# A change to a kernel

A Trainium2 kernel in raw Bass. Each change is traced through the code before it is run; then its result is given, and at the end why.

## The inputs

From the reference program:

~~~python
D_MODEL = 1024
BATCH = 1
SEQ = 2048
DEPTH = 2
DEC_BATCH = 8
DEC_SEQ = 4
PAST_LEN = 4096
PAGE_SIZE = 128
N_MIXERS = 2
N_A = (DEPTH + 1) // 2
N_B = DEPTH // 2
D_PLE = 256
EPS = 1e-6
D_RNN = D_MODEL
N_LRU_BLOCKS = 8
LRU_BLOCK = D_RNN // N_LRU_BLOCKS
CONV_W = 4
LRU_C = 8.0
HEAD_DIM = 64
N_HEADS = D_MODEL // HEAD_DIM
N_KV = N_HEADS // 4
GROUP = N_HEADS // N_KV
Q_W = N_HEADS * HEAD_DIM
KV_W = N_KV * HEAD_DIM
D_ATT = Q_W
WINDOW = 128
BLOCK = 128
ALIBI_MAX = 8.0
NEG_INF = -1e30
kernel_name = 'hybrid_rglru_swa_sink_decoder_step'
_drawn_inputs = setup_inputs
def setup_inputs(seed: int = 0) -> dict:
    key = jax.random.key(seed)
    ks = jax.random.split(key, 26)
    def nrm(k, shape, scale):
        return jax.random.normal(k, shape, jnp.float32) * scale
    a0 = jax.random.uniform(ks[20], (N_A, D_RNN), jnp.float32, 0.9, 0.999)
    s0 = a0 ** (1.0 / LRU_C)
    return {
        'x_prompt': nrm(ks[0], (BATCH, SEQ, D_MODEL), 1.0),
        'x_sample': nrm(ks[1], (DEC_BATCH, DEC_SEQ, D_MODEL), 1.0),
        'p_prompt': nrm(ks[2], (DEPTH, BATCH, SEQ, D_PLE), 1.0),
        'p_sample': nrm(ks[3], (DEPTH, DEC_BATCH, DEC_SEQ, D_PLE), 1.0),
        'state_lru_h': nrm(ks[4], (N_A, DEC_BATCH, D_RNN), 0.5),
        'state_conv': nrm(ks[5], (N_A, DEC_BATCH, CONV_W - 1, D_RNN), 1.0),
        'cache_k': nrm(ks[6], (N_B, DEC_BATCH, WINDOW, N_KV, HEAD_DIM), 1.0),
        'cache_v': nrm(ks[7], (N_B, DEC_BATCH, WINDOW, N_KV, HEAD_DIM), 1.0),
        'norm_g': 1.0 + nrm(ks[8], (DEPTH, D_MODEL), 0.02),
        'final_norm_g': 1.0 + nrm(ks[9], (D_MODEL,), 0.02),
        'ple_norm_g': 1.0 + nrm(ks[10], (DEPTH, D_MODEL), 0.02),
        'w_ple_gate': nrm(ks[11], (DEPTH, D_MODEL, D_MODEL), D_MODEL ** -0.5),
        'w_ple_proj': nrm(ks[12], (DEPTH, D_PLE, D_MODEL), D_PLE ** -0.5),
        'w_in_a': nrm(ks[13], (N_A, D_MODEL, 2 * D_RNN), D_MODEL ** -0.5),
        'conv_w_a': nrm(ks[14], (N_A, CONV_W, D_RNN), CONV_W ** -0.5),
        'conv_b_a': nrm(ks[15], (N_A, D_RNN), 0.01),
        'w_rgate': nrm(ks[16], (N_A, N_LRU_BLOCKS, LRU_BLOCK, LRU_BLOCK), LRU_BLOCK ** -0.5),
        'b_rgate': nrm(ks[17], (N_A, D_RNN), 0.01),
        'w_igate': nrm(ks[18], (N_A, N_LRU_BLOCKS, LRU_BLOCK, LRU_BLOCK), LRU_BLOCK ** -0.5),
        'b_igate': nrm(ks[19], (N_A, D_RNN), 0.01),
        'lru_lambda': jnp.log(s0) - jnp.log1p(-s0),
        'w_out_a': nrm(ks[21], (N_A, D_RNN, D_MODEL), D_RNN ** -0.5),
        'w_in_b': nrm(ks[22], (N_B, D_MODEL, Q_W + 2 * KV_W + D_ATT), D_MODEL ** -0.5),
        'sinks': nrm(ks[23], (N_B, N_HEADS), 0.5),
        'w_out_b': nrm(ks[24], (N_B, D_ATT, D_MODEL), D_ATT ** -0.5),
    }
def setup_inputs(seed=0):
    import zlib
    import numpy as np
    out = dict(_drawn_inputs(seed))
    spreads = {}
    factors = {'final_norm_g': 8.11, 'ple_norm_g': 29.313, 'b_rgate': 8.0, 'b_igate': 8.0, 'sinks': 7.054}
    for name, (base, spread) in spreads.items():
        noise = np.random.default_rng([zlib.crc32(name.encode()), seed]).standard_normal(out[name].shape)
        drawn = base * np.exp(spread * noise) if base else spread * noise
        out[name] = jnp.asarray(drawn.astype(out[name].dtype))
    for name, factor in factors.items():
        out[name] = (out[name] * factor).astype(out[name].dtype)
    return out
~~~

## The kernel

This version passes the check below. Parts that the changes do not touch are left out, as marked.

~~~python
from contextlib import ExitStack
import concourse.bass as bass
from concourse import mybir
F32 = mybir.dt.float32
F32R = mybir.dt.float32r
ALU = mybir.AluOpType
ACT = mybir.ActivationFunctionType
AX_X = mybir.AxisListType.X
D = 1024
KT = D // 128
SEQ = 2048
GROUPS = 4
TP = SEQ // GROUPS
NSEQ, ST = 8, 4
SG = NSEQ // GROUPS
TS = SG * ST
T = TP + TS
C = T // 2
TB = C - TS
TAPS = 4
PREV = TAPS - 1
SEG = PREV + ST
PAD = 2
FLAT = TP + PAD + SG * SEG
XBW = FLAT + PREV
S0 = TP + PAD
NH, HD, NKV = 16, 64, 4
WIN = 128
BLK = 128
NB = TP // BLK
NU = NB * NKV
SW = WIN + ST
EPS = 1e-6
MASKED = 1e33
ORDER = [("X", 0), ("X", 1), ("X", 2)]
# ... lines 36 to 47 left out
G1 = len(ORDER)
ORDER += [("g", m) for m in range(KT)]
O1 = len(ORDER)
ORDER += [("o", m) for m in range(KT)]
Z1 = len(ORDER)
for _m in range(KT):
# ... lines 54 to 61 stand in the diff
_turn = 0
for _b in ORDER:
# ... lines 64 to 75 left out
V_G0, V_G1, V_P0, V_P1, V_FIN = 0, 8, 16, 24, 32
V_CW, V_CB, V_BR, V_BI, V_LAM, V_SINK, V_SINKS = 40, 72, 80, 88, 96, 104, 120
# ... lines 78 to 84 stand in the diff
        self.per, self.head, self.step = per, head, step
    def at(self, g, n):
        if isinstance(g, tuple):
            g, n = g[0], n + g[1] * self.per
        assert (isinstance(g, int) and g) or self.head + n > 0
        return g * (self.per * self.step) + (self.head + n) * self.step
def build(nc, A):
    ctx = ExitStack()
    with ctx:
# ... lines 94 to 97 left out
        def sb(name, shape, dt=F32):
            n = 4
            for s in shape:
                n *= s
            off = place[0]
            place[0] += (n + 31) // 32 * 32
            return sb_at(name, shape, dt, off)
        H = sb("resid", [KT, T])
        a_at = place[0]
        Ahi = sb("a_hi", [KT, T], F32R)
        Alo = sb("a_lo", [KT, T], F32R)
        Bhi = sb("b_hi", [KT, T], F32R)
        Blo = sb("b_lo", [KT, T], F32R)
        Q = sb_at("q", [KT, T], F32, a_at)
        LR = sb("lru_or_o", [4, FLAT])
# ... lines 113 to 118 left out
        VN = sb_at("vs_new", [SG, NKV * HD], F32, p_at + 8 * 2 * SG * SW + 4 * SG * NKV * HD)
# ... lines 120 to 123 left out
        WRI = sb("w_ri", [2 * KT, 128])
# ... lines 125 to 134 left out
        SC = sb_at("scores", [3, 4, 2 * BLK], F32, t_at)
        PT = sb_at("probs_t", [2, 4 * BLK], F32, t_at + 12288)
        VT = sb_at("v_t", [2, T], F32, t_at)
        PS_ = sb_at("p_stage", [2, T], F32, t_at)
# ... lines 139 to 145 stand in the diff
        ACC = sb("square_sum", [T])
        ACCN = sb("square_sum_in0", [T])
        DIST = sb("dist", [2 * BLK])
# ... lines 149 to 151 left out
        ONE = sb("ones", [128])
        VEC = sb("vec", [NVEC])
# ... lines 154 to 156 left out
        OS = sb("os", [KT, TS])
# ... lines 158 to 169 left out
        PSUM = ctx.enter_context(nc.psum_tensor("psum", [128, 8, 512], F32))
# ... lines 171 to 174 left out
        def samples(ap):
            return ap.rearrange("p (s t) -> p s t", t=ST)
        def segments(ap):
            return ap.rearrange("p (s w) -> p s w", w=SEG)
        def stage(name, per, head=0, step=1):
            return Stage(nc, ctx, name, per, head, step)
# ... lines 181 to 184 left out
        w_in = [stage(f"w_in{i}", NBLK // STAGE, step=16) for i in range(STAGE)]
# ... lines 186 to 200 left out
        hi = {o: stage(o + "_hi", KT) for o in ops}
        lo = {o: stage(o + "_lo", KT) for o in ops}
        p_hi, p_lo = stage("p_hi_done", 2), stage("p_lo_done", 2)
        norms = ("in0", "fin", "pl0", "in1", "pl1")
        squared = {o: stage("sq_" + o, KT) for o in norms}
# ... lines 206 to 211 stand in the diff
        ri_done = stage("ri_done", KT)
# ... lines 213 to 216 left out
        lru_done = stage("lru_done", KT)
        tanh_done = stage("tanh_done", 4 * KT)
        y_val = {o: stage(o + "_val", KT) for o in ("y0", "y1")}
# ... lines 220 to 226 left out
        p_ready = stage("p_ready", NU + 1)
        t_done = stage("t_done", NU + 1)
# ... lines 229 to 234 stand in the diff
        act_chain = stage("act_chain", ACT_CHAIN)
        block = ctx.enter_context(nc.Block())
        @block.sync
        def _(sp):
            def load_weights(g, j):
                if not (isinstance(g, int) and j < STAGE):
                    sp.wait_ge(w_lo.sem, w_lo.at(g, j - STAGE + 1))
                c, s = j % NBLK, j % STAGE
                if is_small(c):
                    n = KT * (ORDER[c][0] == "p") + ORDER[c][1]
                    sp.dma_start(WS[:, s, 0:2, :], A["w_small"][n]).then_inc(w_in[s].sem, 16)
                else:
                    n = sum(not is_small(x) for x in range(c))
                    sp.dma_start(WS[:, s, :, :], A["w_big"][n]).then_inc(w_in[s].sem, 16)
# ... lines 249 to 257 left out
            def load_x(g, k, group):
                if k >= 2 or not isinstance(g, int):
                    sp.wait_ge(lo["in0"].sem, lo["in0"].at(g, k - 1))
                sp.dma_start(XS[:, k % 2, :], group_of(A["x"], group)[:, k, :]).then_inc(x_in[k % 2].sem, 16)
            load_x(0, 0, 0)
            load_x(0, 1, 0)
# ... lines 264 to 277 stand in the diff
                    if c == 11:
# ... lines 279 to 306 left out
                        sp.dma_start(vo[WIN - ST:], VN[0:ST]).then_inc(kv_out.sem, 16)
# ... lines 308 to 315 stand in the diff
            sp.dma_start(A["h_out"], HC[:]).then_inc(end_out.sem, 16)
            sp.dma_start(A["conv_out"], CC[:]).then_inc(end_out.sem, 16)
            sp.dma_start(A["k_out"], K[:, :, 0:BLK]).then_inc(end_out.sem, 16)
            sp.dma_start(A["v_out"], V[:, 0, :]).then_inc(end_out.sem, 16)
            sp.wait_ge(end_out.sem, 5 * 16)
# ... lines 321 to 328 stand in the diff
                n = 2 if is_small(j) else KT
                pool.wait_ge(w_hi.sem, w_hi.at(g, j + 1))
                nc.gpsimd.tensor_tensor(WL[:, j % RING, 0:n, :], WS[:, j % STAGE, 0:n, :],
                                        WH[:, j % RING, 0:n, :].bitcast(F32), ALU.subtract).then_inc(w_lo.sem, 1)
            def add_square(g, o, k):
                acc = ACCN if o == "in0" else ACC
                slot = {"fin": 0, "in0": 1}.get(o, k % 2)
                pool.wait_ge(squared[o].sem, squared[o].at(g, k + 1))
# ... lines 337 to 368 stand in the diff
            def link(g, ins):
                chain[0] += 1
                ins.then_inc(act_chain.sem, 1)
                act.wait_ge(act_chain.sem, act_chain.at(g, chain[0]))
            def split_high(g, j):
                act.wait_ge(w_in[j % STAGE].sem, w_in[j % STAGE].at(g, j // STAGE + 1))
                if not (isinstance(g, int) and j < RING):
                    act.wait_ge(proj_done.sem, proj_done.at(g, j - RING + 1))
                n = 2 if is_small(j) else KT
                nc.scalar.activation(WH[:, j % RING, 0:n, :], WS[:, j % STAGE, 0:n, :], ACT.Copy).then_inc(w_hi.sem, 1)
# ... lines 379 to 385 left out
            def scaled_high(g, o, k, dst, src, col):
                nc.scalar.activation(dst, src, ACT.Copy, scale=VEC[:, col:col + 1]).then_inc(hi[o].sem, 1)
            def x_tile(g, k):
                act.wait_ge(x_in[k % 2].sem, x_in[k % 2].at(g, k // 2 + 1))
                square(g, "in0", k, XS[:, k % 2, :])
                scaled_high(g, "in0", k, Ahi[:, k, :], XS[:, k % 2, :], V_G0 + k)
            def root(g, n, banks, dst):
# ... lines 393 to 401 stand in the diff
                    act.wait_ge(lru_done.sem, lru_done.at(g, n))
# ... lines 403 to 410 left out
                link(g, nc.scalar.activation(AA[:], TR[:], ACT.Exp, scale=C1[:, 0, n:n + 1], bias=C1[:, 0, n:n + 1]))
                nc.scalar.activation(TR[:], AA[:], ACT.Square).then_inc(decay_done.sem, 1)
# ... lines 413 to 421 stand in the diff
                for i in range(4):
                    nc.scalar.activation(sc[:, i, 0:width], sc[:, i, 0:width], ACT.Exp, bias=NM[:, s, i:i + 1],
                                         accum_out=DEN[:, s, i:i + 1])
                nc.scalar.activation(ES[:, s, :], ES[:, s, :], ACT.Exp).then_inc(exp_done.sem, 1)
            act.wait_ge(consts_in.sem, 6 * 16)
            act.wait_ge(dve_setup.sem, 2)
# ... lines 428 to 455 stand in the diff
                        square(g, o, m, H[:, m, :])
                        scaled_high(g, o, m, dst[:, m, :], H[:, m, :], V_P + m)
                        if m == 6:
# ... lines 459 to 462 left out
                            nc.scalar.activation(Phi[:], PS_[:], ACT.Copy).then_inc(p_hi.sem, 1)
# ... lines 464 to 472 stand in the diff
                        scaled_high(g, "in1", m, Bhi[:, m, :], H[:, m, :], V_G1 + m)
                    if kind == "p":
                        act.wait_ge(h_new["fin"].sem, h_new["fin"].at(g, m + 1))
                        square(g, "fin", m, H[:, m, :])
                    if c in (Q1 + 1, Q1 + 2):
# ... lines 478 to 481 left out
                        nc.scalar.activation(VN[0:ST, :, t * 128:(t + 1) * 128],
# ... lines 483 to 514 stand in the diff
                                 bias=EPT[:, 0:1]).then_inc(root_done.sem, 1)
        @block.vector
        def _(dve):
            v = nc.vector
            chain = [0]
            def link(g, ins):
                chain[0] += 1
                ins.then_inc(dve_chain.sem, 1)
                dve.wait_ge(dve_chain.sem, dve_chain.at(g, chain[0]))
            def product(g, c):
                dve.wait_ge(proj_done.sem, proj_done.at(g, c + 1))
            def low(g, o, k, dst_lo, dst_hi, src, col):
# ... lines 527 to 545 stand in the diff
                v.tensor_tensor(xb[:, PREV + C:PREV + TP], PSUM[:, 2 * p + 1, 0:TB], RN[:, C:TP], ALU.mult)
                v.tensor_tensor(seg[:, :, PREV:], samples(PSUM[:, 2 * p + 1, TB:C]), samples(RN[:, TP:T]),
                                ALU.mult).then_inc(proj_free.sem, 1)
                dve.wait_ge(proj_free.sem, proj_free.at(g, AT["X", n] + 1))
# ... lines 550 to 561 left out
            def recur(g, n):
                dve.wait_ge(decay_done.sem, decay_done.at(g, n + 1))
                v.scalar_tensor_tensor(TR[:], TR[:], 1.0, TH[:], ALU.add, ALU.mult).then_inc(q2_done.sem, 1)
                dve.wait_ge(xc_done.sem, xc_done.at(g, n + 1))
                v.scalar_tensor_tensor(TI[:], TI[:], 1.0, XC[:, n % 2, :], ALU.add, ALU.mult)
                link(g, v.memset(segments(AA[:, S0:])[:, :, PREV - 1], 0.0))
# ... lines 568 to 573 stand in the diff
            def half_gate(g, c, slot, r):
# ... lines 575 to 583 stand in the diff
                product(g, c + 1)
                v.scalar_tensor_tensor(halves(GH[:, s, :]), halves(TG[:, s, :]), 1.0, pair(3), ALU.add,
                                       ALU.mult).then_inc(proj_free.sem, 1)
# ... lines 587 to 610 left out
            def divide(g, ev, sc, width):
# ... lines 612 to 614 left out
                link(g, v.reciprocal(DEN[:, s, :], DEN[:, s, :]))
# ... lines 616 to 626 stand in the diff
                ins.then_inc(dve_setup.sem, 1)
# ... lines 628 to 650 left out
            for n in range(FREE_HEAD):
# ... lines 652 to 657 stand in the diff
                link(g, v.memset(XB[:, :, PREV + TP:PREV + S0], 0.0))
                for c in range(NBLK):
# ... lines 660 to 685 stand in the diff
                    if kind in "Oo":
# ... lines 687 to 694 left out
                        if m == KT - 1:
# ... lines 696 to 698 left out
                            v.tensor_tensor(Plo[:], PS_[:], Phi[:].bitcast(F32), ALU.subtract).then_inc(p_lo.sem, 1)
                    if kind in "Zz":
                        i = (KT if kind == "Z" else 3 * KT) + m
                        if m == 0:
                            inverse(g, N_PL0 if kind == "Z" else N_PL1, R[:])
# ... lines 704 to 716 stand in the diff
                            dve.wait_ge(state_out.sem, state_out.at(g, 2))
# ... lines 718 to 727 left out
                    if kind == "q":
# ... lines 729 to 731 left out
                        if m == KT - 1:
                            dve.wait_ge(proj_free.sem, proj_free.at(g, c + 1))
                            for s in range(SG):
                                ins = v.tensor_copy(
                                    QS[:, s, :, 0:2 * ST].rearrange("p k (j t) -> p k j t", t=ST),
# ... lines 737 to 743 stand in the diff
                                        ALU.add).then_inc(s_read.sem, 1)
                        dve.wait_ge(s_read.sem, s_read.at(g, 1))
# ... lines 746 to 766 stand in the diff
                        v.tensor_copy(DIST0[:], DIST[:]).then_inc(carry_done.sem, 1)
                assert chain[0] == DVE_CHAIN, chain[0]
            chain[0] = 0
            dve.wait_ge(root_done.sem, root_done.at(GROUPS, 1))
            link(GROUPS, v.reciprocal(R[:], R[:]))
            for k in range(KT):
                final(GROUPS, k)
        @block.tensor
        def _(pe):
            def project(g, c, hi_t, lo_t, ready, k0=0, k1=None):
                nk = 2 if is_small(c) else KT
                k1 = nk if k1 is None else k1
# ... lines 779 to 782 left out
                for k in range(k0, k1):
                    if ready is not None:
                        pe.wait_ge(ready.sem, ready.at(g, k + 1))
                    for n, (w, x) in enumerate(((WH, hi_t), (WH, lo_t), (WL, hi_t))):
                        for a in range(2):
                            ins = nc.tensor.matmul(PSUM[:, 2 * p + a, 0:C], w[:, s, k, :], x[:, k, a * C:(a + 1) * C],
                                                   start=(k == 0 and n == 0), stop=(k == nk - 1 and n == 2))
                if k1 == nk:
# ... lines 791 to 797 stand in the diff
                ins.then_inc(ms_done.sem, 1)
            def final_sum(g):
                pe.wait_ge(added["fin"].sem, added["fin"].at(g, 0))
                pe.wait_ge(proj_free.sem, proj_free.at(g, 0))
                for a in range(2):
                    ins = nc.tensor.matmul(PSUM[:, 6 + a, 0:C], ONE[:], ACC[:, a * C:(a + 1) * C], start=True, stop=True)
                ins.then_inc(ms_done.sem, 1)
# ... lines 805 to 830 left out
            def unit_scores(g, u):
                kv, b = divmod(u, NB)
                pe.wait_ge(s_read.sem, s_read.at(g, u + 1))
                for j in range(2):
                    for par in range(2):
                        h0 = 64 * par
                        keys = K if key_half(kv, par) else KX
                        ins = nc.tensor.matmul(PSUM[:, 4 + par, j * 2 * BLK:(j + 1) * 2 * BLK],
                                               Q[h0:h0 + 64, 2 * kv + j, b * BLK:(b + 1) * BLK],
                                               keys[h0:h0 + 64, kv // 2, b * BLK:(b + 2) * BLK], start=True, stop=True)
                ins.then_inc(s_done.sem, 1)
# ... lines 842 to 862 left out
            def sample_scores(g):
                for kv in range(NKV):
                    for s in range(SG):
                        for par in range(2):
                            h0 = 64 * par
                            keys = KS if key_half(kv, par) else KSX
                            ins = nc.tensor.matmul(PSUM[32 * kv:32 * kv + 32, 4 + par, s * SW:(s + 1) * SW],
                                                   QS[h0:h0 + 64, s, kv, :], keys[h0:h0 + 64, kv // 2, s, :],
                                                   start=True, stop=True)
# ... lines 872 to 878 stand in the diff
                    ins = nc.tensor.matmul(PSUM[0:ST, 7, i * 128:(i + 1) * 128], ss[:, i * SW + WIN:(i + 1) * SW],
                                           IDN[:], start=True, stop=True)
                ins.then_inc(t_done.sem, 1)
            def sample_values(g):
# ... lines 883 to 885 left out
                for par in range(2):
                    for s in range(SG):
                        for kv in range(NKV):
# ... lines 889 to 892 left out
                            ins = nc.tensor.matmul(o, VN[0:ST, s, kv * HD:(kv + 1) * HD], PT[0:ST, 1, cols],
                                                   start=False, stop=True)
                ins.then_inc(o_done.sem, 1)
# ... lines 896 to 919 stand in the diff
                        project(g, c, Phi, Plo, None)
                    elif kind in "Zzkvq":
                        a, b, o = (Ahi, Alo, "pl0") if kind == "Z" else (Bhi, Blo, "pl1" if kind == "z" else "in1")
                        if c in (Z0, L1, Z1):
                            project(g, c, a, b, lo[o])
                            n = {Z0: N_PL0, L1: N_IN1, Z1: N_PL1}[c]
# ... lines 926 to 931 stand in the diff
                        turn_values(g, 1)
                    if c == G1 - 1:
                        project(g, G1, Bhi, Blo, None, 0, KT // 2)
                        pe.wait_ge(q_ready.sem, q_ready.at(g, 1))
# ... lines 936 to 955 stand in the diff
# ... lines 956 to 981 left out
    for kv in range(NKV):
# ... lines 983 to 1039 left out
~~~

## The check

Each version is built for the chip and then run in the instruction-level simulator with its race detector on. The run must end, and the outputs must be finite and agree with the reference within bounds. A version can fail by a data race, a semaphore race, a deadlock, NaN or inf, wrong values, a read of memory that it has not written, or a refusal by the build. The simulator fills memory that was never written with NaN and refuses most reads of bytes that still belong to an earlier tile.

## Change 1, to the kernel above

~~~diff
--- before.py
+++ after.py
@@ -54,8 +54,11 @@
     ORDER += [("z", _m), ("p", _m)]
 NBLK = len(ORDER)
 AT = {b: c for c, b in enumerate(ORDER)}
-RING, STAGE = 3, 2
+RING, STAGE = 4, 2
+AHEAD = RING - 1
 assert NBLK % RING == 0 and NBLK % STAGE == 0
+FILL = (KT - 2) * KT // NU
+WHOLE = {max(0, -(-KT * (j - 1) // FILL) - 1): j for j in range(1, KT)}
 RI_BEFORE = {2: 0, 3: 1}
 RI_BEFORE.update({2 * n: n for n in range(2, KT)})
 PAIR = []
@@ -78,7 +81,7 @@
 NVEC = 124
 N_IN0, N_FIN, N_PL0, N_IN1, N_PL1 = range(5)
 NORMS = 5
-DVE_CHAIN, ACT_CHAIN = 146, 8
+DVE_CHAIN, ACT_CHAIN = 129, 8
 class Stage:
     def __init__(self, nc, ctx, name, per, head=0, step=1):
         self.sem = ctx.enter_context(nc.semaphore(name))
@@ -139,7 +142,7 @@
         XS = sb_at("x_stage", [2, T], F32, t_at + 8 * T)
         assert 16384 <= place[0] - t_at and 16 * T <= place[0] - t_at
         GH = sb("gate_half", [2, T])
-        TG = sb("gate_tanh", [2, T])
+        TG = sb("gate_tanh", [3, T])
         R = sb("inv_rms", [T])
         RN = sb("inv_rms_in0", [T])
         SQ = sb("square", [2, T])
@@ -206,6 +209,7 @@
         added = {o: stage("add_" + o, KT - 1, head=int(o == "fin")) for o in norms}
         ms_done = stage("ms_done", NORMS)
         root_done = stage("root_done", NORMS)
+        rn_ready = stage("rn_ready", 1)
         h_new = {o: stage("h_" + o, KT) for o in ("in1", "fin")}
         y_fin = stage("y_fin", KT)
         xc_done = stage("xc_done", KT)
@@ -229,6 +233,7 @@
         pt_ready = stage("pt_ready", NU + 1)
         o_done = stage("o_done", NU + 1)
         o_read = stage("o_read", NU)
+        silu_done = stage("silu_done", 2 * KT)
         os_read = stage("os_read", 1)
         carry_done = stage("carry_done", 1)
         dve_chain = stage("dve_chain", DVE_CHAIN)
@@ -264,14 +269,16 @@
             for dst, src in ((VEC[:], A["vec"]), (DIST[:], A["dist"][0]), (DIST0[:], A["dist"][1]),
                              (TBS[:], A["bias_s"]), (IDN[:], A["ident"]), (WRI[:], A["w_ri"])):
                 sp.dma_start(dst, src).then_inc(consts_in.sem, 16)
-            load_weights(0, 0)
-            load_weights(0, 1)
+            for j in range(STAGE):
+                load_weights(0, j)
             sp.dma_start(H[:], A["x"][0]).then_inc(h_in.sem, 16)
             for k in range(2, KT):
                 load_x(0, k, 0)
+            for j in range(STAGE, AHEAD):
+                load_weights(0, j)
             with sp.Fori(0, GROUPS) as g:
                 for c in range(NBLK):
-                    load_weights(g, c + STAGE)
+                    load_weights(g, c + AHEAD)
                     if c == 0:
                         sp.dma_start(CST[:], group_of(A["conv_state"], g)).then_inc(state_in.sem, 16)
                         sp.dma_start(HST[:], group_of(A["h_state"], g)).then_inc(state_in.sem, 16)
@@ -308,8 +315,11 @@
                     if c == O1 + 4:
                         sp.wait_ge(proj_done.sem, proj_done.at(g, O1 + 1))
                         sp.dma_start(PS_[:], group_of(A["p1"], g)).then_inc(p_in.sem, 16)
-                    if c > Z1 and (c - Z1) % 2:
-                        load_x((g, 1), (c - Z1) // 2, g + 1)
+                    if c == O1 + 5:
+                        load_x((g, 1), 0, g + 1)
+                        load_x((g, 1), 1, g + 1)
+                    if c > Z1 and (c - Z1) % 2 and (c - Z1) // 2 + 2 < KT:
+                        load_x((g, 1), (c - Z1) // 2 + 2, g + 1)
             sp.wait_ge(y_fin.sem, y_fin.at(GROUPS, KT))
             sp.dma_start(A["y_out"][GROUPS], H[:]).then_inc(end_out.sem, 16)
             sp.wait_ge(carry_done.sem, carry_done.at(GROUPS, 0))
@@ -321,8 +331,8 @@
             sp.wait_ge(y_out.sem, y_out.at(GROUPS, 0))
             sp.wait_ge(state_out.sem, state_out.at(GROUPS, 0))
             sp.wait_ge(kv_out.sem, kv_out.at(GROUPS, 0))
-            for s in range(STAGE):
-                sp.wait_ge(w_in[s].sem, w_in[s].at(GROUPS, 1))
+            for j in range(AHEAD):
+                sp.wait_ge(w_in[j % STAGE].sem, w_in[j % STAGE].at(GROUPS, j // STAGE + 1))
         @block.gpsimd
         def _(pool):
             def split_low(g, j):
@@ -337,32 +347,68 @@
                 if k >= 2:
                     pool.wait_ge(added[o].sem, added[o].at(g, k - 1))
                 nc.gpsimd.tensor_tensor(acc[:], acc[:], SQ[:, slot, :], ALU.add).then_inc(added[o].sem, 1)
+            def y_value(g, o, i, t):
+                pool.wait_ge(silu_done.sem, silu_done.at(g, i + 1))
+                tg = TG[:, t % 3]
+                if o == "y0":
+                    nc.gpsimd.tensor_tensor(tg[:, 0:TP], tg[:, 0:TP], LR[:, t % 4, 0:TP], ALU.mult)
+                    ins = nc.gpsimd.tensor_tensor(samples(tg[:, TP:T]), samples(tg[:, TP:T]),
+                                                  segments(LR[:, t % 4, S0:])[:, :, PREV:], ALU.mult)
+                else:
+                    pool.wait_ge(o_read.sem, o_read.at(g, 4 * (t // 2) + NB))
+                    nc.gpsimd.tensor_tensor(tg[:, 0:TP], tg[:, 0:TP], LR[:, t % 4, 0:TP], ALU.mult)
+                    ins = nc.gpsimd.tensor_tensor(tg[:, TP:T], tg[:, TP:T], OS[:, t, :], ALU.mult)
+                ins.then_inc(y_val[o].sem, 1)
+            def y_low(g, o, t, dst_lo, dst_hi):
+                pool.wait_ge(hi[o].sem, hi[o].at(g, t + 1))
+                nc.gpsimd.tensor_tensor(dst_lo[:, t, :], TG[:, t % 3, :], dst_hi[:, t, :].bitcast(F32),
+                                        ALU.subtract).then_inc(lo[o].sem, 1)
             nc.gpsimd.memset(ONE[:], 1.0).then_inc(memset_done.sem, 1)
             for t in (HC, CC, K, KX, V, QS):
                 nc.gpsimd.memset(t[:], 0.0).then_inc(memset_done.sem, 1)
             nc.gpsimd.memset(ACC[:], 0.0).then_inc(added["fin"].sem, 1)
             nc.gpsimd.memset(EPT[:], EPS).then_inc(memset_done.sem, 1)
-            split_low(0, 0)
-            split_low(0, 1)
+            for j in range(STAGE):
+                split_low(0, j)
             for k in range(1, KT):
                 add_square(0, "in0", k)
+            for j in range(STAGE, AHEAD):
+                split_low(0, j)
             with pool.Fori(0, GROUPS) as g:
                 for c in range(NBLK):
                     kind, m = ORDER[c - 1] if c else ("", 0)
-                    sum_first = m and kind in "Oo" or m == KT - 1
-                    if not sum_first:
-                        split_low(g, c + 2)
+                    if kind == "G":
+                        y_value(g, "y0", m, m)
+                        split_low(g, c + AHEAD)
+                        y_low(g, "y0", m, Blo, Bhi)
+                        continue
+                    if kind == "g":
+                        split_low(g, c + AHEAD)
+                        if m in (1, 3, 4, 6):
+                            kv = (1, 3, 4, 6).index(m)
+                            for t in (2 * kv, 2 * kv + 1):
+                                y_value(g, "y1", KT + t, t)
+                            for t in (2 * kv, 2 * kv + 1):
+                                y_low(g, "y1", t, Alo, Ahi)
+                        continue
+                    sum_first = m and kind in "Oo" or kind in "Pp"
+                    if not kind or not sum_first:
+                        split_low(g, c + AHEAD)
                     if m and kind in "Oo":
                         add_square(g, "pl0" if kind == "O" else "pl1", m)
-                    if m and kind == "P":
+                    if kind == "P" and m > 1:
+                        add_square(g, "in1", m - 1)
+                    if kind == "P" and m == KT - 1:
                         add_square(g, "in1", m)
-                    if m and kind == "p":
-                        add_square(g, "fin", m)
-                        add_square((g, 1), "in0", m)
-                    if sum_first:
-                        split_low(g, c + 2)
+                    if kind == "p":
+                        if m > 1:
+                            add_square(g, "fin", m - 1)
+                        if m < KT - 1:
+                            add_square((g, 1), "in0", m + 1)
+                    if kind and sum_first:
+                        split_low(g, c + AHEAD)
+                add_square(g, "fin", KT - 2)
                 add_square(g, "fin", KT - 1)
-                add_square((g, 1), "in0", KT - 1)
         @block.scalar
         def _(act):
             chain = [0]
@@ -393,9 +439,12 @@
                 act.wait_ge(ms_done.sem, ms_done.at(g, n + 1))
                 nc.scalar.activation(halves(dst), PSUM[:, banks:banks + 2, 0:C], ACT.Sqrt, scale=1.0 / D,
                                      bias=EPT[:, 0:1]).then_inc(root_done.sem, 1)
-            def gate_tanh(g, c, slot):
+            def gate_tanh(g, c, o=None):
+                t = ORDER[c][1]
                 act.wait_ge(proj_free.sem, proj_free.at(g, c + 1))
-                nc.scalar.activation(TG[:, slot, :], GH[:, slot, :], ACT.Tanh).then_inc(tanh_done.sem, 1)
+                if o and t >= 3:
+                    act.wait_ge(lo[o].sem, lo[o].at(g, t - 2))
+                nc.scalar.activation(TG[:, t % 3 if o else t % 2, :], GH[:, t % 2, :], ACT.Tanh).then_inc(tanh_done.sem, 1)
             def gates(g, n):
                 act.wait_ge(ri_done.sem, ri_done.at(g, n + 1))
                 if n:
@@ -413,9 +462,9 @@
             def decay_root(g, n):
                 act.wait_ge(q2_done.sem, q2_done.at(g, n + 1))
                 nc.scalar.activation(TR[:], TR[:], ACT.Sqrt, scale=0.25).then_inc(q2_root.sem, 1)
-            def y_high(g, o, t, dst, slot):
+            def y_high(g, o, t, dst):
                 act.wait_ge(y_val[o].sem, y_val[o].at(g, t + 1))
-                nc.scalar.activation(dst[:, t, :], TG[:, slot, :], ACT.Copy).then_inc(hi[o].sem, 1)
+                nc.scalar.activation(dst[:, t, :], TG[:, t % 3, :], ACT.Copy).then_inc(hi[o].sem, 1)
             def exps(g, ev, sc, width):
                 s = ev if ev == 0 else 1 + (ev - 1) % 3
                 act.wait_ge(nm_ready.sem, nm_ready.at(g, ev + 1))
@@ -428,28 +477,29 @@
             nc.scalar.activation(SP[:, 1, :], SP[:, 0, :], ACT.Exp, scale=-1.0).then_inc(act_setup.sem, 1)
             act.wait_ge(dve_setup.sem, 3)
             act.wait_ge(memset_done.sem, 8)
-            split_high(0, 0)
-            split_high(0, 1)
+            for j in range(STAGE):
+                split_high(0, j)
             for k in range(KT):
                 x_tile(0, k)
+            for j in range(STAGE, AHEAD):
+                split_high(0, j)
+            root(0, N_IN0, 4, RN[:])
             with act.Fori(0, GROUPS) as g:
                 chain[0] = 0
                 for c in range(NBLK):
                     kind, m = ORDER[c]
                     if kind == "g":
                         continue
-                    split_high(g, c + 2)
+                    split_high(g, c + AHEAD)
+                    if c and ORDER[c - 1][0] == "G":
+                        y_high(g, "y0", ORDER[c - 1][1], Bhi)
                     if c == 1:
-                        root(g, N_IN0, 4, RN[:])
                         root(g, N_FIN, 6, R[:])
                     if c in RI_BEFORE:
                         gates(g, RI_BEFORE[c])
-                    if kind == "G":
-                        gate_tanh(g, c, m % 2)
-                    if c in RI_BEFORE:
                         decay_root(g, RI_BEFORE[c])
                     if kind == "G":
-                        y_high(g, "y0", m, Bhi, m % 2)
+                        gate_tanh(g, c, "y0")
                     if kind in "Oo":
                         o, V_P, dst = ("pl0", V_P0, Ahi) if kind == "O" else ("pl1", V_P1, Bhi)
                         act.wait_ge(proj_free.sem, proj_free.at(g, c + 1))
@@ -464,9 +514,14 @@
                     if c in (Z0, L1, Z1):
                         root(g, {Z0: N_PL0, L1: N_IN1, Z1: N_PL1}[c], 4, R[:])
                     if kind in "Zz":
-                        gate_tanh(g, c, m % 2)
+                        gate_tanh(g, c)
                         if kind == "z":
-                            x_tile((g, 1), m)
+                            if m == 0:
+                                x_tile((g, 1), 0)
+                            if m < KT - 1:
+                                x_tile((g, 1), m + 1)
+                            else:
+                                root((g, 1), N_IN0, 4, RN[:])
                     if kind == "P":
                         act.wait_ge(h_new["in1"].sem, h_new["in1"].at(g, m + 1))
                         square(g, "in1", m, H[:, m, :])
@@ -483,32 +538,34 @@
                                              PSUM[0:ST, 4 + t, 0:SG * 128].rearrange("p (s f) -> p s f", f=128),
                                              ACT.Copy).then_inc(v_ready.sem, 1)
                     if c == G1 - 1:
-                        split_high(g, G1 + 2)
-                        exps(g, 0, SC[:, 1].rearrange("p a b -> p (a b)")[:, 0:4 * SW].rearrange(
+                        split_high(g, G1 + AHEAD)
+                        exps(g, 0, SC[:, 2].rearrange("p a b -> p (a b)")[:, 0:4 * SW].rearrange(
                             "p (i w) -> p i w", w=SW), SW)
-                        gate_tanh(g, G1, 0)
+                        gate_tanh(g, G1, "y1")
+                        exps(g, 1, SC[:, 0], 2 * BLK)
                         act.wait_ge(t_done.sem, t_done.at(g, 1))
                         nc.scalar.activation(PT[:, 0, :], PSUM[:, 6, :], ACT.Copy)
                         nc.scalar.activation(PT[0:ST, 1, :], PSUM[0:ST, 7, :], ACT.Copy).then_inc(pt_ready.sem, 1)
-                        exps(g, 1, SC[:, 0], 2 * BLK)
                         for u in range(NU):
                             kv, b = divmod(u, NB)
                             if u + 1 < NU:
                                 exps(g, u + 2, SC[:, (u + 1) % 3], 2 * BLK)
                             act.wait_ge(t_done.sem, t_done.at(g, u + 2))
                             nc.scalar.activation(PT[:], PSUM[:, 6:8, :], ACT.Copy).then_inc(pt_ready.sem, 1)
-                            if u % 2 == 0 and u // 2 + 1 < KT:
-                                split_high(g, G1 + u // 2 + 3)
+                            if u in WHOLE:
+                                split_high(g, G1 + WHOLE[u] + AHEAD)
                             act.wait_ge(o_done.sem, o_done.at(g, u + 2))
                             s = 2 * (kv % 2)
                             nc.scalar.activation(LR[:, s:s + 2, b * BLK:(b + 1) * BLK],
                                                  PSUM[:, 6, 0:2 * BLK].rearrange("p (j q) -> p j q", j=2),
                                                  ACT.Copy).then_inc(o_read.sem, 1)
-                            if b == NB - 1:
-                                for t in (2 * kv, 2 * kv + 1):
-                                    y_high(g, "y1", t, Ahi, t % 2)
-                            if u % 2 and u // 2 + 1 < KT:
-                                gate_tanh(g, G1 + u // 2 + 1, (u // 2 + 1) % 2)
+                            if b == 0 and u:
+                                for t in (2 * kv - 2, 2 * kv - 1):
+                                    y_high(g, "y1", t, Ahi)
+                            if u in WHOLE:
+                                gate_tanh(g, G1 + WHOLE[u], "y1")
+                        y_high(g, "y1", KT - 2, Ahi)
+                        y_high(g, "y1", KT - 1, Ahi)
                 assert chain[0] == ACT_CHAIN, chain[0]
             act.wait_ge(ms_done.sem, ms_done.at(GROUPS, 1))
             nc.scalar.activation(halves(R[:]), PSUM[:, 6:8, 0:C], ACT.Sqrt, scale=1.0 / D,
@@ -527,19 +584,20 @@
                 dve.wait_ge(hi[o].sem, hi[o].at(g, k + 1))
                 v.scalar_tensor_tensor(dst_lo[:, k, :], src, VEC[:, col:col + 1], dst_hi[:, k, :].bitcast(F32),
                                        ALU.mult, ALU.subtract).then_inc(lo[o].sem, 1)
-            def y_low(g, o, k, dst_lo, dst_hi, slot):
-                dve.wait_ge(hi[o].sem, hi[o].at(g, k + 1))
-                v.tensor_tensor(dst_lo[:, k, :], TG[:, slot, :], dst_hi[:, k, :].bitcast(F32),
-                                ALU.subtract).then_inc(lo[o].sem, 1)
             def inverse(g, n, dst):
                 dve.wait_ge(root_done.sem, root_done.at(g, n + 1))
-                link(g, v.reciprocal(dst, dst))
+                ins = v.reciprocal(dst, dst)
+                if n == N_IN0:
+                    ins.then_inc(rn_ready.sem, 1)
+                else:
+                    link(g, ins)
             def conv(g, n, p):
                 xb = XB[:, n % 2, :]
                 product(g, AT["X", n])
                 seg = segments(xb[:, S0 + PREV:])
                 if n == 0:
                     dve.wait_ge(state_in.sem, state_in.at(g, 2))
+                    dve.wait_ge(rn_ready.sem, rn_ready.at(g, 1))
                 v.tensor_copy(seg[:, :, 0:PREV], CST[:, n])
                 v.tensor_copy(xb[:, 0:PREV], CC[:, n])
                 v.tensor_tensor(xb[:, PREV:PREV + C], PSUM[:, 2 * p, 0:C], RN[:, 0:C], ALU.mult)
@@ -568,6 +626,8 @@
                 dve.wait_ge(q2_root.sem, q2_root.at(g, n + 1))
                 link(g, v.tensor_tensor(TI[:], TI[:], TR[:], ALU.mult))
                 link(g, v.tensor_copy(segments(TI[:, S0:])[:, :, PREV - 1], HST[:, n]))
+                if n >= 4:
+                    dve.wait_ge(y_val["y0"].sem, y_val["y0"].at(g, n - 3))
                 link(g, v.tensor_tensor_scan(LR[:, n % 4, :], AA[:], TI[:], HC[:, n:n + 1], ALU.mult, ALU.add))
                 v.tensor_copy(HSO[:, n], segments(LR[:, n % 4, S0:])[:, :, SEG - 1])
                 v.tensor_copy(HC[:, n:n + 1], LR[:, n % 4, TP - 1:TP]).then_inc(lru_done.sem, 1)
@@ -575,9 +635,11 @@
                 product(g, c)
                 v.scalar_tensor_tensor(halves(GH[:, slot, :]), pair(PAIR[c]), 0.5, halves(r), ALU.mult,
                                        ALU.mult).then_inc(proj_free.sem, 1)
-            def silu(g, i, slot):
-                dve.wait_ge(tanh_done.sem, tanh_done.at(g, i + 1))
-                link(g, v.scalar_tensor_tensor(TG[:, slot, :], TG[:, slot, :], 1.0, GH[:, slot, :], ALU.add, ALU.mult))
+            def silu(g, i):
+                dve.wait_ge(tanh_done.sem, tanh_done.at(g, (i if i < KT else i + KT) + 1))
+                tg = TG[:, i % KT % 3, :]
+                v.scalar_tensor_tensor(tg, tg, 1.0, GH[:, i % 2, :], ALU.add, ALU.mult)\
+                 .then_inc(silu_done.sem, 1)
             def embed(g, c, i, m, o):
                 s = m % 2
                 dve.wait_ge(tanh_done.sem, tanh_done.at(g, i + 1))
@@ -616,11 +678,6 @@
                 for i in range(4):
                     ins = v.tensor_scalar(sc[:, i, 0:width], sc[:, i, 0:width], DEN[:, s, i:i + 1], None, ALU.mult)
                 ins.then_inc(p_ready.sem, 1)
-            def gated(g, t):
-                s = t % 2
-                silu(g, 2 * KT + t, s)
-                v.tensor_tensor(TG[:, s, 0:TP], TG[:, s, 0:TP], LR[:, t % 4, 0:TP], ALU.mult)
-                v.tensor_tensor(TG[:, s, TP:T], TG[:, s, TP:T], OS[:, t, :], ALU.mult).then_inc(y_val["y1"].sem, 1)
             n_set = [0]
             def setup(ins):
                 n_set[0] += 1
@@ -652,6 +709,7 @@
                 v.memset(SP[:, n, :], 0.0).then_inc(proj_free.sem, 1)
             for k in range(KT):
                 low(0, "in0", k, Alo, Ahi, XS[:, k % 2, :], V_G0 + k)
+            inverse(0, N_IN0, RN[:])
             with dve.Fori(0, GROUPS) as g:
                 chain[0] = 0
                 dve.wait_ge(lo["in0"].sem, lo["in0"].at(g, KT))
@@ -660,26 +718,16 @@
                     kind, m = ORDER[c]
                     if kind == "g":
                         continue
+                    if c in RI_BEFORE:
+                        recur(g, RI_BEFORE[c])
+                    if kind == "X":
+                        conv(g, m, PAIR[c])
                     if c == 2:
-                        recur(g, 0)
-                    if c == 1:
-                        inverse(g, N_IN0, RN[:])
-                        conv(g, 0, PAIR[0])
-                        conv(g, 1, PAIR[1])
                         inverse(g, N_FIN, R[:])
-                    if kind == "X" and c > 1:
-                        conv(g, m, PAIR[c])
                     if kind == "G":
                         half_gate(g, c, m % 2, RN[:])
-                    if c in RI_BEFORE and c > 2:
-                        recur(g, RI_BEFORE[c])
-                    if kind == "G":
-                        silu(g, m, m % 2)
-                        v.tensor_tensor(TG[:, m % 2, 0:TP], TG[:, m % 2, 0:TP], LR[:, m % 4, 0:TP], ALU.mult)
-                        v.tensor_tensor(samples(TG[:, m % 2, TP:T]), samples(TG[:, m % 2, TP:T]),
-                                        segments(LR[:, m % 4, S0:])[:, :, PREV:], ALU.mult)\
-                         .then_inc(y_val["y0"].sem, 1)
-                        y_low(g, "y0", m, Blo, Bhi, m % 2)
+                        dve.wait_ge(lru_done.sem, lru_done.at(g, m + 1))
+                        silu(g, m)
                     if 3 <= c < 7:
                         final(g, 2 * (c - 3))
                         final(g, 2 * (c - 3) + 1)
@@ -704,13 +752,15 @@
                         half_gate(g, c, m % 2, R[:])
                         if kind == "Z" and m:
                             low(g, "in1", m - 1, Blo, Bhi, H[:, m - 1, :], V_G1 + m - 1)
-                        if kind == "z" and m:
-                            low((g, 1), "in0", m - 1, Alo, Ahi, XS[:, (m - 1) % 2, :], V_G0 + m - 1)
+                        if kind == "z":
+                            for k in ((0, 1) if m == 0 else (m + 1,)):
+                                if k < KT:
+                                    low((g, 1), "in0", k, Alo, Ahi, XS[:, k % 2, :], V_G0 + k)
                         embed(g, c, i, m, "in1" if kind == "Z" else "fin")
                         if m == KT - 1 and kind == "Z":
                             low(g, "in1", m, Blo, Bhi, H[:, m, :], V_G1 + m)
                         if m == KT - 1 and kind == "z":
-                            low((g, 1), "in0", m, Alo, Ahi, XS[:, m % 2, :], V_G0 + m)
+                            inverse((g, 1), N_IN0, RN[:])
                     if kind == "k":
                         if m == 0:
                             inverse(g, N_IN1, R[:])
@@ -737,7 +787,7 @@
                                     Q[:, :, TP + s * ST:TP + (s + 1) * ST].rearrange("p (k j) t -> p k j t", j=2))
                             ins.then_inc(q_ready.sem, 1)
                     if c == G1 - 1:
-                        ss = SC[:, 1].rearrange("p a b -> p (a b)")[:, 0:4 * SW]
+                        ss = SC[:, 2].rearrange("p a b -> p (a b)")[:, 0:4 * SW]
                         s4 = ss.rearrange("p (i w) -> p i w", w=SW)
                         dve.wait_ge(s_done.sem, s_done.at(g, 1))
                         v.tensor_tensor(ss.rearrange("p (a w) -> p a w", a=2), PSUM[:, 4:6, 0:SG * SW], TBS[:],
@@ -746,21 +796,23 @@
                         row_max(g, 0, s4, V_SINKS)
                         half_gate(g, G1, 0, R[:])
                         divide(g, 0, s4, SW)
-                        dve.wait_ge(o_done.sem, o_done.at(g, 1))
-                        v.tensor_copy(OS[:].rearrange("p a b -> p (a b)"), PSUM[:, 6, 0:KT * TS]).then_inc(os_read.sem, 1)
                         scores(g, 0)
+                        silu(g, KT)
                         for u in range(NU):
                             kv, b = divmod(u, NB)
                             if u + 1 < NU:
                                 scores(g, u + 1)
+                            if u == 0:
+                                dve.wait_ge(o_done.sem, o_done.at(g, 1))
+                                v.tensor_copy(OS[:].rearrange("p a b -> p (a b)"),
+                                              PSUM[:, 6, 0:KT * TS]).then_inc(os_read.sem, 1)
                             divide(g, u + 1, SC[:, u % 3], 2 * BLK)
-                            if b == NB - 1:
-                                dve.wait_ge(o_read.sem, o_read.at(g, u + 1))
-                                for t in (2 * kv, 2 * kv + 1):
-                                    gated(g, t)
-                                    y_low(g, "y1", t, Alo, Ahi, t % 2)
-                            if u % 2 and u // 2 + 1 < KT:
-                                half_gate(g, G1 + u // 2 + 1, (u // 2 + 1) % 2, R[:])
+                            if u in WHOLE:
+                                j = WHOLE[u]
+                                half_gate(g, G1 + j, j % 2, R[:])
+                            elif u - 1 in WHOLE:
+                                silu(g, KT + WHOLE[u - 1])
+                        silu(g, 2 * KT - 1)
                         for t in (K, KX):
                             v.tensor_copy(t[:, :, 0:BLK], t[:, :, TP:TP + BLK])
                         v.tensor_copy(V[:, 0, :], V[:, NB, :])
@@ -791,7 +843,7 @@
                     ins.then_inc(proj_done.sem, 1)
             def mean_square(g, o, acc, roots):
                 pe.wait_ge(added[o].sem, added[o].at(g, KT - 1))
-                if roots:
+                if roots is not None:
                     pe.wait_ge(root_done.sem, root_done.at(g, roots))
                 for a in range(2):
                     ins = nc.tensor.matmul(PSUM[:, 4 + a, 0:C], ONE[:], acc[:, a * C:(a + 1) * C], start=True, stop=True)
@@ -872,7 +924,7 @@
                 ins.then_inc(s_done.sem, 1)
             def sample_turn(g):
                 pe.wait_ge(p_ready.sem, p_ready.at(g, 1))
-                ss = SC[:, 1].rearrange("p a b -> p (a b)")
+                ss = SC[:, 2].rearrange("p a b -> p (a b)")
                 for i in range(4):
                     nc.tensor.transpose(PSUM[:, 6, i * 128:(i + 1) * 128], ss[:, i * SW:i * SW + WIN], IDN[:])
                 for i in range(4):
@@ -896,24 +948,30 @@
             pe.wait_ge(consts_in.sem, 6 * 16)
             pe.wait_ge(memset_done.sem, 8)
             nc.tensor.matmul(PSUM[:, 0, 0:128], ONE[:], ONE[:], start=True, stop=True).then_inc(proj_done.sem, 1)
+            mean_square(0, "in0", ACCN, None)
             with pe.Fori(0, GROUPS) as g:
                 for c in range(NBLK):
                     kind, m = ORDER[c]
-                    if c == 1:
-                        mean_square(g, "in0", ACCN, 0)
-                        final_sum(g)
                     if c in RI_BEFORE:
                         gate_products(g, RI_BEFORE[c])
                     if c == G1 - 1:
                         pe.wait_ge(k_swapped.sem, k_swapped.at(g, 4))
                         pe.wait_ge(ks_in.sem, ks_in.at(g, 3))
                         pe.wait_ge(v_ready.sem, v_ready.at(g, 2))
-                    if kind in "XG":
+                    if c == 1:
+                        project(g, c, Ahi, Alo, None, 0, KT // 2)
+                        final_sum(g)
+                        project(g, c, Ahi, Alo, None, KT // 2)
+                    elif kind in "XG":
                         project(g, c, Ahi, Alo, lo["in0"] if c == 0 else None)
-                    elif kind == "O":
-                        project(g, c, Bhi, Blo, lo["y0"] if m == 0 else None)
-                    elif kind == "o":
-                        project(g, c, Ahi, Alo, lo["y1"] if m == 0 else None)
+                    elif kind in "Oo":
+                        a, b, o = (Bhi, Blo, "y0") if kind == "O" else (Ahi, Alo, "y1")
+                        if m == 0:
+                            for k0, k1 in ((0, KT - 2), (KT - 2, KT)):
+                                project(g, c, a, b, lo[o], k0, k1)
+                                project(g, c + 1, a, b, None, k0, k1)
+                        if m > 1:
+                            project(g, c, a, b, None)
                     elif kind in "Pp":
                         if m == 0:
                             pe.wait_ge(p_lo.sem, p_lo.at(g, 1 + (kind == "p")))
@@ -926,6 +984,8 @@
                             mean_square(g, o, ACC, n)
                         else:
                             project(g, c, a, b, None)
+                        if c == Z1 + 2 * (KT - 1):
+                            mean_square((g, 1), "in0", ACCN, 0)
                     if c == Q1:
                         turn_values(g, 0)
                     if c == Q1 + 1:
@@ -936,20 +996,21 @@
                         project(g, G1, Bhi, Blo, None, KT // 2)
                         sample_scores(g)
                         project(g, G1 + 1, Bhi, Blo, None, 0, KT // 2)
+                        unit_scores(g, 0)
+                        project(g, G1 + 1, Bhi, Blo, None, KT // 2)
                         sample_turn(g)
+                        unit_scores(g, 1)
                         sample_values(g)
-                        unit_scores(g, 0)
-                        unit_scores(g, 1)
                         for u in range(NU):
                             if u + 2 < NU:
                                 unit_scores(g, u + 2)
                             unit_turn(g, u)
-                            j = G1 + 1 + (u + 1) // 2
-                            if j < O1:
-                                if u % 2 == 0:
-                                    project(g, j, Bhi, Blo, None, KT // 2)
-                                else:
-                                    project(g, j, Bhi, Blo, None, 0, KT // 2)
+                            k = 2 * KT + FILL * u
+                            end = k + FILL
+                            while k < end:
+                                stop = min(end, (k // KT + 1) * KT)
+                                project(g, G1 + k // KT, Bhi, Blo, None, k % KT, stop - k // KT * KT)
+                                k = stop
                             unit_values(g, u)
             final_sum(GROUPS)
 def kernel(**inputs):
~~~

### Trace

1. Hunks in order.
 - RING 4, STAGE 2, AHEAD 3; FILL and WHOLE are new.
 - DVE_CHAIN goes from 146 to 129.
 - TG has three slots.
 - Semaphores `rn_ready` (1 per group) and `silu_done` (16 per group) are new.
 - SP: weight prefetch by AHEAD, and next-group x loads moved to O1+5 and later.
 - Pool: `y_value` and `y_low` moved here, squares reordered.
 - ACT: the in0 root is moved before the loop and to z7 of each group; tanh and y_high reordered.
 - DVE: silu without link, the in0 inverse moved, LR guarded by `y_val`.
 - PE: the in0 mean square moved before the loop and to z7; projections split; sample scores moved to SC slot 2.

2. Weight ring. With 8 X, 8 G, 8 O, 16 Z/P, 12 k/v/q, 8 g, 8 o and 16 z/p blocks, NBLK is 84, divisible by 4 and 2. `load_weights(g, c + AHEAD)` with c=0 is j=3 and waits `w_lo.at(g, 2)`, so block 1 has left stage slot 1. `split_high` of j=3 waits `proj_done.at(g, 0)`; of j=4, `proj_done.at(g, 1)`, so block 0 has been read from ring slot 0. The end waits are w_in[0] for two loads and w_in[1] for one, which matches three prefetched blocks. This closes with the waits above.

3. Chain count. Sixteen linked silus (8 G, 8 g) and one linked in0 inverse disappear: 146 - 17 = 129. The assert holds.

4. Attention fill. FILL = 48 // 16 = 3, and WHOLE = {0:1, 2:2, 5:3, 7:4, 10:5, 13:6, 15:7}. PE covers k = 16+3u to 19+3u, so block 2 (k to 24) ends at u=2, and block 7 (k to 64) at u=15. Both match WHOLE.

5. Can the TG slots deadlock there? tanh t=3 at u=5 waits `lo["y1"]` count 1. Pool reaches t=0 at m=1 after `split_low(G1+5)`, whose split_high ran at u=2; `y_high` of t=0,1 is at u=4. For t=5 at u=10, count 3 needs pool m=3: split_low G1+7 (split high at u=7), silu 3 at u=6, y_high at u=8. For t=7 at u=15, count 5 needs pool m=4: silu 5 at u=11, y_high at u=12. No cycle is visible.

6. Is LR overwritten before Pool reads it? `recur` for n>=4 waits `y_val["y0"].at(g, n - 3)`, so the old slot n-4 has been read. For y1, Pool waits `o_read.at(g, 4 * (t // 2) + NB)`.

7. XS overlaps SC in bytes (4160 to 8320 of the t region). The moved loads at c = O1+5 follow SP's wait on `proj_done.at(g, O1 + 1)` at O1+4, and block O1 needs all of `lo["y1"]`. PE's unit transposes of SC precede that block in its FIFO of matmuls. This overlap is ordered.

8. Squares. At z7 Pool handles ("p", 6): fin 5 and in0 7; fin 6 and 7 follow the block loop. x_tile 7 was issued at z6. The in0 sum thus has its seven additions before `mean_square((g, 1), "in0", ACCN, 0)`.

9. Now the norm counters. `ms_done` and `root_done` are Stages with per=5, head=0, so at(g, n) = 5g + n. Before the change each group incremented in the order in0, fin, pl0, in1, pl1, so four groups gave 20 and `final_sum(GROUPS)` gave 21.

10. After the change: PE's pre-loop `mean_square(0, "in0", ACCN, None)` gives 1. Group 0 gives fin 2, pl0 3, in1 4, pl1 5, then in0 of the next group 6. Inside the loop the waits fit: `root(g, N_FIN...)` waits 5g+2, `root((g, 1), N_IN0...)` waits 5g+6.

11. Does the last group skip the next-group in0? The PE line stands under `if c == Z1 + 2 * (KT - 1)` in every trip of `pe.Fori(0, GROUPS)`, with no test on g. ACT's `root((g, 1), N_IN0, 4, RN[:])` is also taken in every trip. At the end of g=3 `ms_done` is therefore 1 + 20 = 21, and `final_sum(GROUPS)` brings it to 22.

12. The tail of ACT is unchanged: `act.wait_ge(ms_done.sem, ms_done.at(GROUPS, 1))`, that is 21. ACT already met 21 for the in0 root at z7 of g=3. After its square of fin tile 7 at p7, nothing further holds the Sqrt that reads `PSUM[:, 6:8, 0:C]`.

13. Might another line order that read? PE's `final_sum` waits `added["fin"].at(GROUPS, 0)`, which needs Pool to add tile 7, which needs ACT's square of tile 7. That makes the matmul follow the square, yet gives no edge from the matmul to the Sqrt, which is next on ACT. The matmul writes banks 6 and 7 while, or after, ACT reads them. The Trainium skill on PSUM says that a TensorE write and a ScalarE read of one bank and quadrant at once collide, with no arbitration; a semaphore must separate them.

14. The same shift hits R. `root_done` is 21 after the last in0 root; the tail DVE wait `root_done.at(GROUPS, 1)` is 21, and ACT's tail Sqrt would be increment 22. DVE can take `reciprocal(R[:], R[:])` without waiting for the Sqrt that writes R. That is a second unordered pair, ACT write against DVE read and write in SBUF.

15. Could the extra in0 be what the tail needs? No: the tail scales the last residual by the fin norm in banks 6 and 7, while in0 goes to banks 4 and 5 and RN.

16. Space: the ring adds 8192 bytes and TG 2080 bytes per partition; several allocations are left out, so no total can be formed. SC slot 2 for the sample scores is used consistently by DVE, ACT and PE.

17. Weighing: the stale counters at the tail hold on every schedule, since both waits are satisfied by increments made during z7 of the last group. Nothing found in the loop fails earlier. The forecast is a data race in the final norm, on banks 6 and 7 and on R; wrong values in the last output group would be the companion symptom.

Verdict before the run: it fails with a data race (chance of passing: 4 in 100).

### Result

The version was refused by the build.

~~~text
AssertionError: Valid range for Sqrt on the Scalar Engine is [0.0, 3.32306998946229e35], got -0.00039143258
~~~

## Trying a fix

Steps 12 to 14 found this fault: `ms_done` is already 21, so the tail Sqrt starts before `final_sum(GROUPS)`. The -0.00039143258 is likely leftover product data scaled by `1.0 / D` plus EPS. Both tail waits must count 22.

~~~diff
--- before.py
+++ after.py
@@ -568,5 +568,5 @@
                         y_high(g, "y1", KT - 1, Ahi)
                 assert chain[0] == ACT_CHAIN, chain[0]
-            act.wait_ge(ms_done.sem, ms_done.at(GROUPS, 1))
+            act.wait_ge(ms_done.sem, ms_done.at(GROUPS, 2))
             nc.scalar.activation(halves(R[:]), PSUM[:, 6:8, 0:C], ACT.Sqrt, scale=1.0 / D,
                                  bias=EPT[:, 0:1]).then_inc(root_done.sem, 1)
@@ -820,5 +820,5 @@
                 assert chain[0] == DVE_CHAIN, chain[0]
             chain[0] = 0
-            dve.wait_ge(root_done.sem, root_done.at(GROUPS, 1))
+            dve.wait_ge(root_done.sem, root_done.at(GROUPS, 2))
             link(GROUPS, v.reciprocal(R[:], R[:]))
             for k in range(KT):
~~~

The 22nd `ms_done` increment belongs to `final_sum(GROUPS)` and the 22nd `root_done` increment to the tail Sqrt, so banks 6 and 7 and R become ordered. Both counts are reached, since neither producer waits on its own consumer, and no space changes. The remaining risk is a second fault that the refusal hid, for instance in the last outputs or in a left-out line. A pass is likely. Chance of passing: 85 in 100.

The patched version passed the check.

The run confirms that waiting for 22 at both tail places removes the refusal, and the check found no further fault in the patched version, which was not run on a chip. The patch cures the fault: each wait now counts the increment that its own producer makes. It gives up no part of the change. The run did not test the two lines singly, nor whose data the Sqrt had read.

## Why change 1 failed

A wait for at least a count orders its reader after a producer only while the count cannot be reached without an increment that is ordered after that producer's work; this follows from `wait_ge` and `Stage.at`. Before the change the loop left both counters at 20, so a wait for 21 needed the tail's own increment. No sum of squares is negative, so the refused operand was not the one that `final_sum(GROUPS)` writes.

The build refuses this version, so no program exists and nothing reaches a chip.

The trace in hindsight. Steps 9 to 14 reached the cause; step 17 went wrong in turning it into a forecast. It said "The forecast is a data race in the final norm" and offered wrong values as the companion symptom. It assumed that the race detector would speak first, without asking what the early instruction would do with its operand.

Step 13 said that the matmul writes "while, or after, ACT reads them", and stopped at the bank collision. The chain that it had itself traced says more: `final_sum` waits for a Pool add that follows ACT's last square, so the Sqrt, next on ACT, very likely reads stale bank contents. The tail line feeds `PSUM[:, 6:8, 0:C]` straight to `ACT.Sqrt`, where only a sum of squares is sure to be non-negative. That made a refusal over the operand's sign a candidate for the first failure.

The second fault, in step 14, is real in the failing version; the patched version removes it through `root_done.at(GROUPS, 2)`.

To carry over. When a counted step is moved ahead of a loop and repeated for the next trip, recount every wait after the loop on the step's counters, since the last trip leaves one increment more than before. When such a wait passes early, follow the stale operand into the function that reads it, because a range check on Sqrt can end the check before a race is reported.
